# A change to a kernel

A Trainium2 kernel in Tile. Each change is traced through the code before it is run; then its result is given, and at the end why.

## The inputs

From the reference program:

~~~python
D_MODEL = 1024
BATCH = 1
SEQ = 256
DEPTH = 2
N_EVEN = (DEPTH + 1) // 2
N_ODD = DEPTH // 2
HEAD_DIM = 64
ATT_HEADS = D_MODEL // (2 * HEAD_DIM)
ATT_WIDTH = ATT_HEADS * HEAD_DIM
ROPE_DIM = HEAD_DIM // 4
ROPE_THETA = 500000.0
DILATED_BRANCHES = ((128, 1), (512, 4), (2048, 16))
ATT_BLOCK = 128
NEG_INF = -1e30
SSM_WIDTH = D_MODEL - ATT_WIDTH
SSM_GROUP = 16
SSM_GROUPS = SSM_WIDTH // SSM_GROUP
SSM_STATE = 64
EVEN_IN = 3 * ATT_WIDTH + SSM_WIDTH
LRU_WIDTH = D_MODEL
LRU_BLOCKS = 4
LRU_BLOCK_DIM = LRU_WIDTH // LRU_BLOCKS
CONV_WIDTH = 4
RG_C = 8.0
FFN_HIDDEN = -(-8 * D_MODEL // (3 * 256)) * 256
NORM_EPS = 1e-6
GRID_W = 64
ROPE_THETA_2 = 10000.0
Q_BLOCK = 128
EPS = 1e-6
N_MIXERS = 2
N_MEM = 256
MEM_HEADS = 4
MEM_HEAD_DIM = 128
MEM_W = MEM_HEADS * MEM_HEAD_DIM
MLA_HEADS = 8
MLA_Q_RANK = 384
MLA_KV_RANK = 256
MLA_NOPE = 128
MLA_ROPE = 64
MLA_V = 128
MLA_IN_W = MLA_Q_RANK + MLA_KV_RANK + MLA_ROPE
GQA_HEADS = 8
GQA_KV_HEADS = 2
GQA_HEAD_DIM = 128
def setup_inputs(seed=0):
    out = dict(first_inputs(seed))
    for name, value in second_inputs(seed + 1).items():
        if name != "x":
            out[name + "_2"] = value
    return out
def setup_inputs(seed=0):
    import zlib
    import numpy as np
    out = dict(_drawn_inputs(seed))
    spreads = {}
    factors = {'s5_a_re': 8.0,
     'rg_conv_b': 2.902,
     'rg_b_r': 8.0,
     'rg_b_i': 8.0,
     'mem_norm_2': 8.0,
     'norm_mix_2': 6.133,
     'memq_norm_2': 8.0,
     'memk_norm_2': 8.0,
     'mla_q_a_norm_2': 8.0,
     'mla_kv_a_norm_2': 8.0,
     'mla_q_norm_2': 8.0,
     'mla_k_norm_2': 8.0,
     'gqa_q_norm_2': 8.0,
     'gqa_k_norm_2': 8.0}
    for name, (base, spread) in spreads.items():
        noise = np.random.default_rng([zlib.crc32(name.encode()), seed]).standard_normal(out[name].shape)
        drawn = base * np.exp(spread * noise) if base else spread * noise
        out[name] = __import__('jax').numpy.asarray(drawn.astype(out[name].dtype))
    for name, factor in factors.items():
        out[name] = (out[name] * factor).astype(out[name].dtype)
    return out
~~~

## The kernel

This version passes the check below. Parts that the changes do not touch are left out, as marked.

~~~python
import math
from contextlib import ExitStack, contextmanager
import concourse.bass as bass
import concourse.tile as tile
from concourse import mybir
from concourse._compat import with_exitstack
from concourse.masks import make_identity
F32 = mybir.dt.float32
F32R = mybir.dt.float32r
I32 = mybir.dt.int32
AF = mybir.ActivationFunctionType
ALU = mybir.AluOpType
AX = mybir.AxisListType
PSUM = bass.MemoryType.PSUM
P = 128
D = 1024
KD = D // P
FF = 2816
EPS = 1e-6
HALVES = (0, 1)
# ... lines 21 to 35 left out
COLS = {}
# ... lines 37 to 51 left out
class Operand:
    def __init__(self, net, K):
        self.net, self.K = net, K
# ... lines 55 to 59 left out
    def span(self, h, k, n=1):
        q, at = self.quad(k), (k % 4) * P
        return q[:, 0, h, at : at + n * P], q[:, 1, h, at : at + n * P]
# ... lines 63 to 65 left out
class Net:
    def __init__(self, ctx, tc, ins, plan):
# ... lines 68 to 73 stand in the diff
        self.wsp = e(tc.tile_pool(name="wsp", bufs=6))
        self.bigs = e(tc.tile_pool(name="bigs", bufs=10))
        self.slots = e(tc.tile_pool(name="slots", bufs=13))
        self.keep = e(tc.tile_pool(name="keep", bufs=4))
# ... lines 78 to 86 left out
    def slot(self, dt=F32):
        return self.slots.tile([P, 512], dt, name=self.name("s"), tag="slot")
    def big(self, dt=F32):
        return self.bigs.tile([P, 2048], dt, name=self.name("b"), tag="big")
# ... lines 91 to 93 left out
    def bank(self):
        return self.mm.tile([P, 512], F32, name=self.name("pm"), tag="pm")
    def tbank(self):
        return self.tr.tile([P, 512], F32, name=self.name("pt"), tag="pt")
    def junkt(self):
        return self.junk.tile([P, 512], F32, name=self.name("j"), tag="j")
    def col(self, name, i=0, n=1):
        at, _ = COLS[name]
        return self.cpk[:, at + i : at + i + n]
# ... lines 103 to 106 left out
    def add(self, out, a, b):
        return self.tt(out, a, b, ALU.add)
    def sub(self, out, a, b):
        return self.tt(out, a, b, ALU.subtract)
    def ts(self, out, a, s1, op0, s2=None, op1=None):
        if op1 is None:
            return self.nc.vector.tensor_scalar(out=out, in0=a, scalar1=s1, scalar2=None, op0=op0)
        return self.nc.vector.tensor_scalar(out=out, in0=a, scalar1=s1, scalar2=s2, op0=op0, op1=op1)
    def stt(self, out, a, s, b, op0, op1):
        return self.nc.vector.scalar_tensor_tensor(out=out, in0=a, scalar=s, in1=b, op0=op0, op1=op1)
    def act(self, out, a, func=AF.Copy, **kw):
        if func == AF.Copy and not isinstance(kw.get("scale", 1.0), float):
            func = AF.Identity
# ... lines 120 to 127 stand in the diff
        while i < len(specs):
            group, n = [], 0
            while i < len(specs) and n + specs[i][3] - specs[i][2] <= 1024:
                w = specs[i][3] - specs[i][2]
                group.append((n, w, specs[i]))
                n += w
                i += 1
            raw = self.wraw.tile([P, 1024], F32, name=self.name("wr"), tag="wr")
            src = self.ins["wall"][self.wall_at : self.wall_at + P * n]
            self.nc.sync.dma_start(out=raw[:, :n], in_=src.rearrange("(p f) -> p f", p=P))
            self.plan.append((self.wall_at, n, [g[2] for g in group]))
            self.wall_at += P * n
            hi = self.wsp.tile([P, 1024], F32R, name=self.name("wh"), tag="wh")
            lo = self.wsp.tile([P, 1024], F32R, name=self.name("wl"), tag="wl")
            self.act(hi[:, :n], raw[:, :n])
            self.sub(lo[:, :n], raw[:, :n], hi[:, :n].bitcast(F32))
            out += [(hi[:, at : at + w], lo[:, at : at + w]) for at, w, _ in group]
        return out
    def mm3(self, out, xs, ws, first, last):
        (xh, xl), (wh, wl) = xs, ws
# ... lines 148 to 161 stand in the diff
        self.ts(za.bitcast(I32), si, -1, ALU.mult, RSQRT_SEED, ALU.add)
        z, y = za, zb
        for _ in range(3):
            if n == 1:
                self.stt(e, z, w, z, ALU.mult, ALU.mult)
# ... lines 167 to 172 left out
    def sumsq(self, src, width, scale=None):
        parts = []
        for a in src:
            s = self.sm()
            self.act(self.junkt()[:, : a.shape[1]], a, AF.Square, scale=math.sqrt(0.5 / width), accum_out=s)
            parts.append(s)
        w = self.sm()
        if len(parts) == 1:
            self.ts(w, parts[0], 0.5 * EPS, ALU.add)
# ... lines 182 to 194 stand in the diff
            self.act(hi, src[:, : n * P])
            self.sub(lo, src[:, : n * P], hi.bitcast(F32))
        else:
            for i in range(n):
                s = slice(i * P, (i + 1) * P)
                self.act(hi[:, s], src[:, s], scale=gains[i])
                self.stt(lo[:, s], src[:, s], gains[i], hi[:, s].bitcast(F32), ALU.mult, ALU.subtract)
    def gains(self, name):
        return [self.col(name, i) for i in range(COLS[name][1])]
    def residual(self, X, h, ps, post, gains, last=False):
        x = self.x[h]
        halfs = [x[:, 0:512], x[:, 512:1024]]
        if post is not None:
            w = self.sumsq(ps, D)
            mg = []
            for c in (0, 1):
                m = self.slot()
# ... lines 212 to 227 stand in the diff
        for c in (0, 1):
            t = self.slot()
            self.nc.sync.dma_start(out=t, in_=self.ins["gpost"][i, :, c * 512 : (c + 1) * 512])
            tiles.append(t)
        return tiles
    def ffn(self, X, r, gate, up, g_at, u_at, down, post, gains, last=False):
        nc = self.nc
        HT = Operand(self, FF // P)
        for c0 in range(0, FF, 512):
            c1 = min(c0 + 512, FF)
            n = c1 - c0
            if n == 512:
                wg = self.weights([(gate, k * P, g_at + c0, g_at + c1) for k in range(KD)])
                wu = self.weights([(up, k * P, u_at + c0, u_at + c1) for k in range(KD)])
            else:
                both = self.weights(
                    [s for k in range(KD) for s in ((gate, k * P, g_at + c0, g_at + c1), (up, k * P, u_at + c0, u_at + c1))]
# ... lines 245 to 260 stand in the diff
            ks = range(k0, min(k0 + 2, KF - tail))
            ws = self.weights([(down, k * P, c * 512, c * 512 + 512) for k in ks for c in (0, 1)])
            for i, k in enumerate(ks):
                for h in HALVES:
                    for c in (0, 1):
                        self.mm3(acc[h][c], HT.span(h, k), ws[2 * i + c], k == 0, False)
        ks = range(KF - tail, KF)
        ws = self.weights([(down, k * P, c * 512, c * 512 + 512) for k in ks for c in (0, 1)])
        X, R = Operand(self, KD), [None, None]
        for h in HALVES:
            for i, k in enumerate(ks):
                for c in (0, 1):
# ... lines 273 to 279 stand in the diff
        def sink(h, ps):
            acc[h].append(ps)
# ... lines 282 to 288 stand in the diff
        self.ts(tmp, tmp, ROUND, ALU.subtract)
        for c in (TWO_PI_1, TWO_PI_2, TWO_PI_3):
            self.stt(ang, tmp, -c, ang, ALU.mult, ALU.add)
        self.ts(ang, ang, SIN_MAX, ALU.min, -SIN_MAX, ALU.max)
        self.act(sin, ang, AF.Sin)
# ... lines 294 to 315 stand in the diff
            for h in HALVES:
                job[0](s3[:, h], h)
            scale = job[1]
            m, l, rl = self.sm(2), self.sm(2), self.sm(2)
            self.nc.vector.tensor_reduce(out=m, in_=s3, axis=AX.X, op=ALU.max)
            if isinstance(scale, float):
                self.ts(m, m, -scale, ALU.mult)
            else:
                for h in HALVES:
                    self.stt(m[:, h : h + 1], m[:, h : h + 1], -1.0, scale[h], ALU.mult, ALU.mult)
            p3 = self.slot().rearrange("p (h k) -> p h k", h=2)
            for h in HALVES:
                self.act(
                    p3[:, h], s3[:, h], AF.Exp, bias=m[:, h : h + 1],
                    scale=scale if isinstance(scale, float) else scale[h], accum_out=l[:, h : h + 1],
                )
# ... lines 332 to 342 stand in the diff
            hi, lo = (t.rearrange("p (a q) -> p a q", a=2) for t in Y.span(h, k, 2))
            self.act(hi, v[:, :, h], scale=scale)
            if scale == 1.0:
                self.sub(lo, v[:, :, h], hi.bitcast(F32))
            else:
# ... lines 348 to 357 stand in the diff
        v = t.rearrange("p (n d) -> p n d", n=nh)
        self.mul(v, v, f.unsqueeze(2).to_broadcast([P, nh, dh]))
    def memory_kv(self, i):
        X, R = self.memory_operand()
        KT = [self.keep.tile([P, 512], F32, name=self.name("mk"), tag="mk") for _ in range(2)]
        V = [self.keep.tile([P, 512], F32, name=self.name("mk"), tag="mk") for _ in range(2)]
        def k_sink(h, ps):
            ke = self.slot()
# ... lines 366 to 380 stand in the diff
        self.linear(X, f"w_mem_kv{i}", 512, 1024, v_sink)
        return KT, V
    def q_mem_sink(self, i, r, state):
        state["q"], state["s"] = [None, None], [None, None]
        def sink(h, ps):
            qe = self.slot()
            self.act(qe, ps, scale=r[h])
            rs = self.rsqrt(self.head_sumsq(qe, 4, 128), 4)
# ... lines 389 to 409 stand in the diff
        tmp, out = self.slot(), self.slot()
        n = nh * dh
        v = t[:, :n].rearrange("p (n d) -> p n d", n=nh)
        o = out[:, :n].rearrange("p (n d) -> p n d", n=nh)
        self.mul(o, v, C.unsqueeze(1).to_broadcast([P, nh, dh]))
# ... lines 415 to 427 left out
        X = Operand(self, KD)
# ... lines 429 to 434 left out
    def memory_operand(self):
        X, R = self.first_operand("memT", "mem_norm"), []
        for h in HALVES:
            rows = [self.slot() for _ in range(2)]
# ... lines 439 to 442 left out
    def s5_setup(self):
# ... lines 444 to 453 left out
        self.act(rho4, xr, AF.Exp, scale=4.0)
        s1, c1, tmp, tmp2 = cst(), cst(), cst(), cst()
# ... lines 456 to 491 left out
        src = {n: sb[:, i * 512 : (i + 1) * 512] for i, n in enumerate(("b_re", "b_im", "c_re", "c_im"))}
        def wide(outr, outi, x, f):
            p1, p2 = self.slot(), self.slot()
# ... lines 495 to 520 left out
        for r, a in enumerate((a1, a2, a3, a4)):
            p1, p2 = self.slot(), self.slot()
# ... lines 523 to 550 left out
        while m < 64:
            sub = m // 32 + 1
# ... lines 553 to 572 left out
    def s5_states(self, U2):
        H = []
        v = lambda t: t.rearrange("p (b j) -> p b j", b=8)
        for g in (0, 1):
# ... lines 577 to 589 left out
            G = []
# ... lines 591 to 609 left out
    def s5_out(self, U2, H, Y):
        ytm = [self.slot(), self.slot()]
        for g in (0, 1):
            ps = self.bank()
            for b in range(8):
# ... lines 615 to 619 left out
                self.mmul(o, self.CA[1][:, w], H[g][1][:, j], False, True)
            y2 = self.slot()
            self.act(y2, ps, AF.Gelu_apprx_tanh)
            for h in HALVES:
                t = self.slot()
                self.nc.vector.tensor_copy(t[:, 0:256].rearrange("p (b j) -> p b j", b=8), y2.rearrange("p (b j) -> p b j", b=8)[:, :, h * 32 : h * 32 + 32])
                self.nc.vector.transpose(ytm[h][:, g * 256 : (g + 1) * 256], t[:, 0:256])
# ... lines 627 to 635 stand in the diff
                    pt[:, g * 256 : (g + 1) * 256].rearrange("p (k q) -> p k q", k=2),
                )
        for g in (0, 1):
            self.heads_out(YS, 2 * g, yf[g])
        ws = self.weights([("w_glu", k * P, 0, 512) for k in range(4)])
        for g in (0, 1):
            ps = self.bank()
            for m in (0, 1):
# ... lines 644 to 649 stand in the diff
                    self.mmul(o, wh[:, w], yl, False, False)
                    self.mmul(o, wl[:, w], yh, False, k == 3)
            th = self.slot()
            self.act(th, ps, AF.Tanh, scale=0.5)
            self.stt(th, th, 1.0, yf[g], ALU.add, ALU.mult)
            self.heads_out(Y, 4 + 2 * g, th, 0.5)
# ... lines 656 to 668 left out
    def even_mixer(self, X, R):
# ... lines 670 to 679 left out
        bias = self.const.tile([P, 512], F32, name="dil_bias")
# ... lines 681 to 691 left out
        self.linear(X, "ev_w_in", 1536, 2048, u_sink)
        self.s5_setup()
# ... lines 694 to 716 stand in the diff
        self.linear(X, "ev_w_in", 0, 512, q_sink)
# ... lines 718 to 724 stand in the diff
    def dilated_attention(self, qT, kT, vz, bias, Y):
        nc = self.nc
        def soft(ps, nh, nk, b):
            p = self.slot()
            p3 = p.rearrange("p (n k) -> p n k", n=nh)
            m, l, rl = self.sm(nh), self.sm(nh), self.sm(nh)
            self.add(p3, ps.rearrange("p (n k) -> p n k", n=nh), b.unsqueeze(1).to_broadcast([P, nh, nk]))
            nc.vector.tensor_reduce(out=m, in_=p3, axis=AX.X, op=ALU.max)
            self.ts(m, m, -1.0, ALU.mult)
            for n in range(nh):
                self.act(p3[:, n], p3[:, n], AF.Exp, bias=m[:, n : n + 1], accum_out=l[:, n : n + 1])
            nc.vector.reciprocal(rl, l)
# ... lines 737 to 742 stand in the diff
            rows = slice(e * 64, e * 64 + 64)
            for i in range(4):
                self.mmul(
                    ps[:, i * P : (i + 1) * P], qT[0][rows, i * P : (i + 1) * P],
                    kT[i // 2][rows, (i % 2) * 256 : (i % 2) * 256 + P], True, True,
                )
            p0.append(soft(ps, 4, P, bias[:, 0:P]))
        for g in (0, 1):
            po = self.bank()
            for e in (0, 1):
                ps = self.bank()
                rows = slice(e * 64, e * 64 + 64)
                for j in (0, 1):
                    self.mmul(
                        ps[:, j * 256 : (j + 1) * 256], qT[1][rows, (2 * g + j) * P : (2 * g + j + 1) * P],
                        kT[g][rows, j * 256 : (j + 1) * 256], True, True,
# ... lines 759 to 776 stand in the diff
        m4, hbr, hbi, e, s, s2 = (self.const.tile([P, 8], F32, name=n) for n in ("m4", "hbr", "hbi", "lru_e", "lru_s", "lru_s2"))
        self.stt(e, lam, -1.0, lam, ALU.mult, ALU.max)
        self.act(e, e, AF.Exp, scale=-1.0)
        self.ts(s, e, 2.0, ALU.add)
# ... lines 781 to 789 left out
        self.ts(s, s, 4.0, ALU.mult)
        self.stt(m4, e, -8.0, s, ALU.mult, ALU.add)
        self.ts(hbr, self.col("b_r", 0, 8), 0.5, ALU.mult)
        self.ts(hbi, self.col("b_i", 0, 8), 0.5, ALU.mult)
        v8 = lambda t: t.rearrange("p (k t) -> p k t", k=8)
        xb, xc = v8(self.big()), v8(self.big())
        def x_sink(c):
# ... lines 797 to 830 stand in the diff
                for m in (0, 1):
                    o = ps[:, m * 256 : (m + 1) * 256]
                    w = slice(q * 256 + m * P, q * 256 + (m + 1) * P)
                    for k in (0, 1):
                        wh, wl = ws[k]
                        xh, xl = v8(XH)[:, 2 * b + k], v8(XL)[:, 2 * b + k]
                        self.mmul(o, wh[:, w], xh, k == 0, False)
                        self.mmul(o, wh[:, w], xl, False, False)
# ... lines 839 to 844 stand in the diff
            self.ts(la[:, n], ta[:, n], 1.0, ALU.add, m4[:, n : n + 1], ALU.mult)
        for n in range(8):
# ... lines 847 to 851 left out
        for n in range(0, 8, 2):
            s = slice(n, n + 2)
            self.stt(ti[:, s], ti[:, s], 1.0, xc[:, s], ALU.add, ALU.mult)
            self.stt(la[:, s], ta[:, s], 1.0, la[:, s], ALU.add, ALU.mult)
# ... lines 856 to 867 stand in the diff
                        y[:, i * P : (i + 1) * P].rearrange("p (r j) -> p r j", r=4),
                        pt[:, i * P : (i + 1) * P].rearrange("p (r j) -> p r j", r=4),
                        hs[:, 4 * c + i, h * P : (h + 1) * P].rearrange("p (j r) -> p r j", r=4),
                    )
                self.parts(Y, h, 4 * c, y, 4)
        return self.project_out(Y, "od_w_out", 2, "ffn_pre1")
    def rope_tables(self, src, dim, nq):
# ... lines 875 to 887 left out
    def mla_layer(self, X, R):
        tabs = self.rope_tables("rope64", 64, 8)
        CQ, CKV = Operand(self, 3), Operand(self, 2)
        rq, rkv = [None, None], [None, None]
        kpT = self.slot()
        Y = Operand(self, 12)
# ... lines 894 to 900 left out
        kv_latent = latent(CKV, rkv, 2, "kv_a")
        def kv_sink(h, ps):
# ... lines 903 to 905 left out
            rs = self.rsqrt(self.sumsq([z[:, 0:64]], 64), 1)
# ... lines 907 to 915 stand in the diff
        self.linear(X, "mla_w_in", 704, 1216, self.q_mem_sink(0, R, mem))
        qT, kT, V = self.big(), self.big(), self.big()
# ... lines 918 to 963 stand in the diff
        qT, kT, V = self.big(), self.slot(), self.slot()
        head = lambda T, n: T.rearrange("p (n t) -> p n t", n=n)
        qs = [[None, None], [None, None]]
        def kv_sink(h, ps):
            t = self.slot()
            self.act(t[:, 0:256], ps[:, 0:256], scale=R[h])
# ... lines 970 to 979 stand in the diff
                self.act(t, ps, scale=R[h])
                rs, sc = self.rsqrt(self.head_sumsq(t, 4, 128), 4), self.sm(4)
# ... lines 982 to 991 stand in the diff
        for c in (0, 1):
            self.linear(X, "gqa_w_in", c * 512, c * 512 + 512, q_sink(c))
        self.linear(X, "gqa_w_in", 1536, 2048, self.q_mem_sink(1, R, mem))
# ... lines 995 to 1005 stand in the diff
        c = self.const
# ... lines 1007 to 1010 left out
        self.x = [c.tile([P, D], F32, name=f"x{h}") for h in HALVES]
        for h in HALVES:
            nc.sync.dma_start(out=self.x[h], in_=ins["x"][h])
        X = self.first_operand("xT", "mix_pre0")
        R = [self.rsqrt(self.sumsq([self.x[h][:, 0:512], self.x[h][:, 512:1024]], D), 1) for h in HALVES]
        X, R = self.even_mixer(X, R)
        self.dump("x_a", X, R)
        X, R = self.ffn(X, R, "gate0", "up0", 0, 0, "down0", 1, "mix_pre1")
        self.dump("x_b", X, R)
        X, R = self.odd_mixer(X, R)
        self.dump("x_c", X, R)
        X, R = self.ffn(X, R, "gate1", "up1", 0, 0, "down1", 3, "mix2_0")
        self.dump("x_d", X, R)
        X, R = self.mla_layer(X, R)
        self.dump("x_e", X, R)
        X, R = self.ffn(X, R, "gu2_0", "gu2_0", 0, FF, "down2_0", None, "mix2_1")
        self.dump("x_f", X, R)
        X, R = self.gqa_layer(X, R)
# ... lines 1029 to 1056 left out
def _shape_constants(order):
# ... lines 1058 to 1063 left out
    bias = np.zeros((P, 512), np.float32)
# ... lines 1065 to 1084 left out
    for name, shape in _INS.items():
# ... lines 1086 to 1094 left out
def _arrays(a, plan):
    import numpy as np
    order = _token_order()
    bias, inv, axial = _shape_constants(order)
# ... lines 1099 to 1124 left out
    for at, n, group in plan:
        dst = wall[at : at + P * n].reshape(P, n)
        o = 0
        for m, r0, c0, c1 in group:
# ... lines 1129 to 1165 left out
    mem = a["mem_2"][0]
# ... lines 1167 to 1170 left out
    post = np.stack([a["norm_mix_post"][0], a["norm_ffn_post"][0], a["norm_mix_post"][1], a["norm_ffn_post"][1]])
# ... lines 1172 to 1188 left out
    for dim, gq, gk in (
        (64, a["mla_q_norm_2"][0, 128:], a["mla_k_norm_2"][0, 128:]),
        (128, a["gqa_q_norm_2"][0], a["gqa_k_norm_2"][0]),
    ):
        cos, sin = axial[dim]
        rows = [cos[:P], sin[:P], cos[P:], sin[P:]]
# ... lines 1195 to 1198 left out
~~~

## The check

Each version is built for the chip and then run in the instruction-level simulator with its race detector on. The run must end, and the outputs must be finite and agree with the reference within bounds. A version can fail by a data race, a semaphore race, a deadlock, NaN or inf, wrong values, a read of memory that it has not written, or a refusal by the build. The simulator fills memory that was never written with NaN and refuses most reads of bytes that still belong to an earlier tile. Tile gives a tile its slot at its first write; tiles of one tag take their slots in the order in which the code first writes them, while other ready work may be reordered; a deadlock over slots is found when the kernel is built.

## Change 1, to the kernel above

~~~diff
--- before.py
+++ after.py
@@ -68,6 +68,9 @@
         self.tc, self.nc, self.ins, self.plan = tc, tc.nc, ins, plan
         self.n = 0
         self.wall_at = 0
+        self.pe_time = 0.0
+        self.pending = []
+        self.running = False
         e = ctx.enter_context
         self.const = e(tc.tile_pool(name="const", bufs=1))
         self.wraw = e(tc.tile_pool(name="wraw", bufs=5))
@@ -120,8 +123,38 @@
         return self.nc.scalar.activation(out, a, func, **kw)
     def mmul(self, out, lhsT, rhs, start, stop):
         self.nc.tensor.matmul(out, lhsT, rhs, start=start, stop=stop)
+        n = 1
+        for d in rhs.shape[1:]:
+            n *= d
+        self.pe_time += max(n, 256) / 2400.0 if rhs.dtype == F32R else n / 600.0
     def transpose(self, out, a):
         self.nc.tensor.transpose(out, a, self.ident)
+        self.pe_time += 0.107
+    def later(self, delay, fn, writes=()):
+        self.pending.append((self.pe_time + delay, fn, set(writes)))
+    def poll(self, due=None):
+        if self.running:
+            return
+        now = self.pe_time if due is None else due
+        ready = [x for x in self.pending if x[0] <= now]
+        if ready:
+            self.pending = [x for x in self.pending if x[0] > now]
+            self.emit(sorted(ready, key=lambda x: x[0]))
+    def emit(self, items):
+        was, self.running = self.running, True
+        for _, fn, _ in items:
+            fn()
+        self.running = was
+    def need(self, *keys):
+        keys = set(keys)
+        while any(x[2] & keys for x in self.pending):
+            last = max(i for i, x in enumerate(self.pending) if x[2] & keys)
+            items, self.pending = self.pending[: last + 1], self.pending[last + 1 :]
+            self.emit(items)
+    def flush(self):
+        while self.pending:
+            items, self.pending = self.pending, []
+            self.emit(items)
     def weights(self, specs):
         out = []
         i = 0
@@ -148,14 +181,21 @@
         self.mmul(out, xh, wh, first, False)
         self.mmul(out, xh, wl, False, False)
         self.mmul(out, xl, wh, False, last)
-    def linear(self, X, mat, c0, c1, sink, halves=HALVES, row0=0):
-        K = X.K
-        ws = self.weights([(mat, row0 + k * P, c0, c1) for k in range(K)])
-        for h in halves:
-            ps = self.bank()[:, : c1 - c0]
-            for k in range(K):
-                self.mm3(ps, X.span(h, k), ws[k], k == 0, k == K - 1)
-            sink(h, ps)
+        self.poll()
+    def group(self, X, h, ws, n, order=None):
+        order = list(range(X.K)) if order is None else order
+        ps = None
+        for k in order:
+            self.need((X, h, k))
+            if ps is None:
+                ps = self.bank()[:, :n]
+            self.mm3(ps, X.span(h, k), ws[k], k == order[0], k == order[-1])
+        return ps
+    def linear(self, X, mat, c0, c1, sink, order=None):
+        order = list(range(X.K)) if order is None else order
+        ws = dict(zip(order, self.weights([(mat, k * P, c0, c1) for k in order])))
+        for h in HALVES:
+            sink(h, self.group(X, h, ws, c1 - c0, order))
     def rsqrt(self, w, n):
         si, za, zb, e = self.sm(n, I32), self.sm(n), self.sm(n), self.sm(n)
         self.ts(si, w.bitcast(I32), 1, ALU.logical_shift_right)
@@ -182,13 +222,19 @@
         else:
             self.ts(w, parts[0], parts[1], ALU.add, 0.5 * EPS, ALU.add)
         return w
-    def to_features(self, X, h, k0, slices, gains=None):
+    def to_features(self, X, h, k0, slices, gains=None, delay=2.0):
         for g in range(0, len(slices), 4):
-            part = slices[g : g + 4]
-            ps = self.tbank()
-            for i, a in enumerate(part):
-                self.transpose(ps[:, i * P : (i + 1) * P], a)
-            self.parts(X, h, k0 + g, ps, len(part), None if gains is None else gains[g : g + 4])
+            def go(g=g, part=slices[g : g + 4]):
+                ps = self.tbank()
+                for i, a in enumerate(part):
+                    self.transpose(ps[:, i * P : (i + 1) * P], a)
+                self.parts(X, h, k0 + g, ps, len(part), None if gains is None else gains[g : g + 4])
+            self.later(delay + 0.1 * g, go, [(X, h, k0 + k) for k in range(g, min(g + 4, len(slices)))])
+    def transpose4(self, slices):
+        pt = self.tbank()
+        for i, a in enumerate(slices):
+            self.transpose(pt[:, i * P : (i + 1) * P], a)
+        return pt
     def parts(self, X, h, k, src, n, gains=None):
         hi, lo = X.span(h, k, n)
         if gains is None:
@@ -212,16 +258,18 @@
                 self.mul(m, ps[c], post[c])
                 mg.append(m)
             r = self.rsqrt(w, 1)
+            delay = 6.0
             for c in (0, 1):
                 self.stt(halfs[c], mg[c], r, halfs[c], ALU.mult, ALU.add)
         else:
+            delay = 2.0
             for c in (0, 1):
                 self.add(halfs[c], ps[c], halfs[c])
         if last:
             for c in (0, 1):
                 self.nc.sync.dma_start(out=self.ins["out"][h, :, c * 512 : (c + 1) * 512], in_=halfs[c])
             return None
-        self.to_features(X, h, 0, [x[:, k * P : (k + 1) * P] for k in range(KD)], self.gains(gains))
+        self.to_features(X, h, 0, [x[:, k * P : (k + 1) * P] for k in range(KD)], self.gains(gains), delay)
         return self.rsqrt(self.sumsq(halfs, D), 1)
     def load_post(self, i):
         tiles = []
@@ -245,16 +293,14 @@
                 )
                 wg, wu = both[0::2], both[1::2]
             for h in HALVES:
-                G, U = self.bank()[:, :n], self.bank()[:, :n]
-                for ps, ws in ((G, wg), (U, wu)):
-                    for k in range(KD):
-                        self.mm3(ps, X.span(h, k), ws[k], k == 0, k == KD - 1)
+                G, U = self.group(X, h, wg, n), self.group(X, h, wu, n)
                 s, t = self.slot(), self.slot()
                 self.act(s[:, :n], G, AF.Silu, scale=r[h])
                 self.stt(t[:, :n], U, r[h], s[:, :n], ALU.mult, ALU.mult)
                 self.to_features(HT, h, c0 // P, [t[:, i * P : (i + 1) * P] for i in range(n // P)])
         gp = None if post is None else self.load_post(post)
         KF = FF // P
+        self.flush()
         acc = {h: [self.bank(), self.bank()] for h in HALVES}
         tail = 6
         for k0 in range(0, KF - tail, 2):
@@ -273,7 +319,7 @@
                     self.mm3(acc[h][c], HT.span(h, k), ws[2 * i + c], False, k == KF - 1)
             R[h] = self.residual(X, h, acc[h], gp, gains, last)
         return X, R
-    def project_out(self, Y, mat, post, gains):
+    def project_out(self, Y, mat, post, gains, order=None):
         gp = None if post is None else self.load_post(post)
         acc = {h: [] for h in HALVES}
         X, R = Operand(self, KD), [None, None]
@@ -282,7 +328,7 @@
             if len(acc[h]) == 2:
                 R[h] = self.residual(X, h, acc[h], gp, gains)
         for c in (0, 1):
-            self.linear(Y, mat, c * 512, c * 512 + 512, sink)
+            self.linear(Y, mat, c * 512, c * 512 + 512, sink, order)
         return X, R
     def sincos(self, ang, sin, cos, tmp):
         self.ts(tmp, ang, 1.0 / (2.0 * math.pi), ALU.mult, ROUND, ALU.add)
@@ -294,22 +340,22 @@
         self.stt(tmp, ang, -1.0, ang, ALU.mult, ALU.max)
         self.ts(tmp, tmp, -1.0, ALU.mult, 0.5 * math.pi, ALU.add)
         self.act(cos, tmp, AF.Sin)
-    def attention(self, jobs, depth=2):
-        late, po = [], [None]
+    def attention(self, jobs, Y):
+        po = [None]
         def finish(i, p3, job):
             if i % 2 == 0:
                 po[0] = self.bank()
-            out = po[0][:, (i % 2) * 256 : (i % 2 + 1) * 256]
-            pt = self.tbank()
-            for kt in (0, 1):
-                for h in HALVES:
-                    self.transpose(pt[:, (kt * 2 + h) * P : (kt * 2 + h + 1) * P], p3[:, h, kt * P : (kt + 1) * P])
+            bank = po[0]
+            out = bank[:, (i % 2) * 256 : (i % 2 + 1) * 256]
+            pt = self.transpose4([p3[:, h, kt * P : (kt + 1) * P] for kt in (0, 1) for h in HALVES])
             pT = self.slot()
             self.act(pT, pt)
-            for kt in (0, 1):
-                self.mmul(out, job[2](kt), pT[:, kt * 256 : (kt + 1) * 256], kt == 0, kt == 1)
-            if i % 2:
-                job[3](po[0])
+            def values():
+                for kt in (0, 1):
+                    self.mmul(out, job[2](kt), pT[:, kt * 256 : (kt + 1) * 256], kt == 0, kt == 1)
+                if i % 2:
+                    self.heads_out(Y, job[3] - 1, bank)
+            self.later(0.8, values, [(Y, h, job[3] - j) for h in HALVES for j in range(i % 2 + 1)])
         for i, job in enumerate(jobs):
             ps = self.bank()
             s3 = ps.rearrange("p (h k) -> p h k", h=2)
@@ -332,11 +378,8 @@
             self.nc.vector.reciprocal(rl, l)
             for h in HALVES:
                 self.ts(p3[:, h], p3[:, h], rl[:, h : h + 1], ALU.mult)
-            late.append((i, p3, job))
-            if len(late) > depth:
-                finish(*late.pop(0))
-        for x in late:
-            finish(*x)
+            self.later(3.0, lambda i=i, p3=p3, job=job: finish(i, p3, job), [(Y, h, job[3] - j) for h in HALVES for j in range(i % 2 + 1)])
+            self.poll()
     def heads_out(self, Y, k, src, scale=1.0):
         v = src.rearrange("p (a h q) -> p a h q", a=2, h=2)
         for h in HALVES:
@@ -348,10 +391,14 @@
                 self.stt(lo, v[:, :, h], scale, hi.bitcast(F32), ALU.mult, ALU.subtract)
     def head_sumsq(self, src, nh, dh):
         sq, w = self.junkt(), self.sm(nh)
-        self.act(sq[:, : nh * dh], src, AF.Square, scale=math.sqrt(0.5 / dh))
-        self.nc.vector.tensor_reduce(
-            out=w, in_=sq[:, : nh * dh].rearrange("p (n d) -> p n d", n=nh), axis=AX.X, op=ALU.add
-        )
+        if nh <= 4:
+            for i in range(nh):
+                self.act(sq[:, :dh], src[:, i * dh : (i + 1) * dh], AF.Square, scale=math.sqrt(0.5 / dh), accum_out=w[:, i : i + 1])
+        else:
+            self.act(sq[:, : nh * dh], src, AF.Square, scale=math.sqrt(0.5 / dh))
+            self.nc.vector.tensor_reduce(
+                out=w, in_=sq[:, : nh * dh].rearrange("p (n d) -> p n d", n=nh), axis=AX.X, op=ALU.add
+            )
         self.ts(w, w, 0.5 * EPS, ALU.add)
         return w
     def scale_heads(self, t, f, nh, dh):
@@ -366,15 +413,15 @@
             self.act(ke, ps, scale=R[h])
             rs = self.rsqrt(self.head_sumsq(ke, 4, 128), 4)
             self.scale_heads(ke, rs, 4, 128)
-            pt = self.tbank()
-            for n in range(4):
-                self.transpose(pt[:, n * P : (n + 1) * P], ke[:, n * P : (n + 1) * P])
-            for j in (0, 1):
-                self.act(
-                    KT[j].rearrange("p (n t) -> p n t", n=2)[:, :, h * P : (h + 1) * P],
-                    pt[:, j * 256 : (j + 1) * 256].rearrange("p (n t) -> p n t", n=2),
-                    scale=self.col(f"memk{i}"),
-                )
+            def go():
+                pt = self.transpose4([ke[:, n * P : (n + 1) * P] for n in range(4)])
+                for j in (0, 1):
+                    self.act(
+                        KT[j].rearrange("p (n t) -> p n t", n=2)[:, :, h * P : (h + 1) * P],
+                        pt[:, j * 256 : (j + 1) * 256].rearrange("p (n t) -> p n t", n=2),
+                        scale=self.col(f"memk{i}"),
+                    )
+            self.later(5.0, go, [("mem_kv", i)])
         def v_sink(h, ps):
             self.act(V[h], ps, scale=R[h])
         self.linear(X, f"w_mem_kv{i}", 0, 512, k_sink)
@@ -389,21 +436,22 @@
             sc = self.sm(4)
             self.ts(sc, rs, 128.0 ** -0.5, ALU.mult)
             state["s"][h] = sc
-            pt = self.tbank()
-            for n in range(4):
-                self.transpose(pt[:, n * P : (n + 1) * P], qe[:, n * P : (n + 1) * P])
-            qT = self.slot()
-            self.act(qT, pt, scale=self.col(f"memq{i}"))
-            state["q"][h] = qT
+            def go():
+                pt = self.transpose4([qe[:, n * P : (n + 1) * P] for n in range(4)])
+                qT = self.slot()
+                self.act(qT, pt, scale=self.col(f"memq{i}"))
+                state["q"][h] = qT
+            self.later(1.0, go, [("mem_q", i)])
         return sink
-    def memory_jobs(self, state, kv, Y, k0):
+    def memory_jobs(self, i, state, kv, k0):
         KT, V = kv
         def job(n):
             def scores(o, h):
+                self.need(("mem_kv", i), ("mem_q", i))
                 k = KT[n // 2][:, (n % 2) * 256 : (n % 2 + 1) * 256]
                 self.mmul(o, state["q"][h][:, n * P : (n + 1) * P], k, True, True)
             scale = [state["s"][h][:, n : n + 1] for h in HALVES]
-            return scores, scale, lambda kt: V[kt][:, n * P : (n + 1) * P], lambda po: self.heads_out(Y, k0 + n - 1, po)
+            return scores, scale, lambda kt: V[kt][:, n * P : (n + 1) * P], k0 + n
         return [job(n) for n in range(4)]
     def axial(self, t, C, S, nh, dh):
         q = dh // 4
@@ -627,9 +675,7 @@
         YS = Operand(self, 4)
         yf = [self.slot(), self.slot()]
         for h in HALVES:
-            pt = self.tbank()
-            for k in range(4):
-                self.transpose(pt[:, k * P : (k + 1) * P], ytm[h][:, k * P : (k + 1) * P])
+            pt = self.transpose4([ytm[h][:, k * P : (k + 1) * P] for k in range(4)])
             for g in (0, 1):
                 self.act(
                     yf[g].rearrange("p (k q) -> p k q", k=2)[:, :, h * P : (h + 1) * P],
@@ -644,6 +690,7 @@
                 o = ps[:, m * 256 : (m + 1) * 256].rearrange("p (h q) -> p h q", h=2)
                 w = slice((2 * g + m) * P, (2 * g + m + 1) * P)
                 for k in range(4):
+                    self.need(*[(YS, h, k) for h in HALVES])
                     yh, yl = YS.both(k)
                     wh, wl = ws[k]
                     self.mmul(o, wh[:, w], yh, k == 0, False)
@@ -694,23 +741,21 @@
         qk_big = self.big()
         qT, kT = ([qk_big[:, i * 512 : (i + 1) * 512] for i in ij] for ij in ((0, 1), (2, 3)))
         vz = [self.slot(), self.slot()]
-        def qk(h, ps):
+        def qk(h, ps, out):
             t = self.slot()
             self.act(t, ps, scale=R[h])
             self.rope(h, t)
-            pt = self.tbank()
-            for i in range(4):
-                self.transpose(pt[:, i * P : (i + 1) * P], t[:, i * P : (i + 1) * P])
-            return pt
+            self.later(3.0, lambda: out(self.transpose4([t[:, i * P : (i + 1) * P] for i in range(4)])), ["qk"])
         def q_sink(h, ps):
-            self.act(qT[h], qk(h, ps), scale=0.125)
+            qk(h, ps, lambda pt: self.act(qT[h], pt, scale=0.125))
         def k_sink(h, ps):
-            pt = qk(h, ps)
-            for g in (0, 1):
-                self.act(
-                    kT[g].rearrange("p (i t) -> p i t", i=2)[:, :, h * P : (h + 1) * P],
-                    pt[:, g * 256 : (g + 1) * 256].rearrange("p (i t) -> p i t", i=2),
-                )
+            def out(pt):
+                for g in (0, 1):
+                    self.act(
+                        kT[g].rearrange("p (i t) -> p i t", i=2)[:, :, h * P : (h + 1) * P],
+                        pt[:, g * 256 : (g + 1) * 256].rearrange("p (i t) -> p i t", i=2),
+                    )
+            qk(h, ps, out)
         def v_sink(h, ps):
             self.act(vz[h], ps, scale=R[h])
         self.linear(X, "ev_w_in", 512, 1024, k_sink)
@@ -718,7 +763,7 @@
         self.linear(X, "ev_w_in", 1024, 1536, v_sink)
         H = self.s5_states(U2)
         Y = Operand(self, KD)
-        self.mem_kv = self.memory_kv(0)
+        self.need("qk")
         self.dilated_attention(qT, kT, vz, bias, Y)
         self.s5_out(U2, H, Y)
         return self.project_out(Y, "ev_w_out", 0, "ffn_pre0")
@@ -737,6 +782,20 @@
             for n in range(nh):
                 self.ts(p3[:, n], p3[:, n], rl[:, n : n + 1], ALU.mult)
             return p3
+        def finish(g, e, j, p0, p1, po):
+            i = 2 * g + j
+            rows = slice(e * 64, e * 64 + 64)
+            pt = self.transpose4([p0[:, i], p1[:, j, 0:P], p1[:, j, P:256]])
+            pT = self.slot()
+            self.act(pT[:, 0:384], pt[:, 0:384])
+            o = po[rows, j * 256 : (j + 1) * 256]
+            hd = slice((2 * i + e) * 64, (2 * i + e) * 64 + 64)
+            def values():
+                self.mmul(o, vz[0][:, hd], pT[:, 0:256], True, False)
+                self.mmul(o[:, P:256], vz[1][:, hd], pT[:, 256:384], False, True)
+                if e == 1 and j == 1:
+                    self.heads_out(Y, 2 * g, po)
+            self.later(0.8, values, [(Y, h, 2 * g + b) for h in HALVES for b in (0, 1)])
         p0 = []
         for e in (0, 1):
             ps = self.bank()
@@ -759,18 +818,10 @@
                     )
                 p1 = soft(ps, 2, 256, bias[:, 256:512])
                 for j in (0, 1):
-                    i = 2 * g + j
-                    pt = self.tbank()
-                    self.transpose(pt[:, 0:P], p0[e][:, i])
-                    self.transpose(pt[:, P : 2 * P], p1[:, j, 0:P])
-                    self.transpose(pt[:, 2 * P : 3 * P], p1[:, j, P:256])
-                    pT = self.slot()
-                    self.act(pT[:, 0:384], pt[:, 0:384])
-                    o = po[rows, j * 256 : (j + 1) * 256]
-                    hd = slice((2 * i + e) * 64, (2 * i + e) * 64 + 64)
-                    self.mmul(o, vz[0][:, hd], pT[:, 0:256], True, False)
-                    self.mmul(o[:, P:256], vz[1][:, hd], pT[:, 256:384], False, True)
-            self.heads_out(Y, 2 * g, po)
+                    self.later(
+                        4.0, lambda a=(g, e, j, p0[e], p1, po): finish(*a), [(Y, h, 2 * g + b) for h in HALVES for b in (0, 1)]
+                    )
+                self.poll()
     def odd_mixer(self, X, R):
         nc = self.nc
         lam = self.col("lam", 0, 8)
@@ -797,34 +848,37 @@
             def sink(h, ps):
                 t = self.slot()
                 self.act(t, ps, scale=R[h])
-                pt = self.tbank()
-                for i in range(4):
-                    self.transpose(pt[:, i * P : (i + 1) * P], t[:, i * P : (i + 1) * P])
-                for i in range(4):
-                    self.act(
-                        xb[:, 4 * c + i, h * P : (h + 1) * P].rearrange("p (j r) -> p r j", r=4),
-                        pt[:, i * P : (i + 1) * P].rearrange("p (r j) -> p r j", r=4),
-                    )
+                def go():
+                    pt = self.transpose4([t[:, i * P : (i + 1) * P] for i in range(4)])
+                    for i in range(4):
+                        self.act(
+                            xb[:, 4 * c + i, h * P : (h + 1) * P].rearrange("p (j r) -> p r j", r=4),
+                            pt[:, i * P : (i + 1) * P].rearrange("p (r j) -> p r j", r=4),
+                        )
+                self.later(1.0, go, [("xb", c)])
             return sink
+        XH, XL = self.big(F32R), self.big(F32R)
+        def conv(c):
+            self.need(("xb", c))
+            for k in range(4 * c, 4 * c + 4):
+                w = [self.col("conv_w", 8 * i + k) for i in range(4)]
+                self.act(xc[:, k], xb[:, k], AF.Identity, scale=w[3], bias=self.col("conv_b", k))
+                for lag in (1, 2, 3):
+                    self.stt(xc[:, k, lag:], xb[:, k, : 256 - lag], w[3 - lag], xc[:, k, lag:], ALU.mult, ALU.add)
+                self.act(v8(XH)[:, k], xc[:, k])
+                self.sub(v8(XL)[:, k], xc[:, k], v8(XH)[:, k].bitcast(F32))
         for c in (0, 1):
             self.linear(X, "od_w_in", c * 512, c * 512 + 512, x_sink(c))
-        XH, XL = self.big(F32R), self.big(F32R)
-        for k in range(8):
-            w = [self.col("conv_w", 8 * i + k) for i in range(4)]
-            self.act(xc[:, k], xb[:, k], AF.Identity, scale=w[3], bias=self.col("conv_b", k))
-            for lag in (1, 2, 3):
-                self.stt(xc[:, k, lag:], xb[:, k, : 256 - lag], w[3 - lag], xc[:, k, lag:], ALU.mult, ALU.add)
-            self.act(v8(XH)[:, k], xc[:, k])
-            self.sub(v8(XL)[:, k], xc[:, k], v8(XH)[:, k].bitcast(F32))
+            self.later(2.0, lambda c=c: conv(c), [("xc", c)])
         gz = [[self.slot(), self.slot()] for _ in HALVES]
         def gate_sink(c):
             def sink(h, ps):
                 self.act(gz[h][c], ps, AF.Gelu_apprx_tanh, scale=R[h])
             return sink
-        for c in (0, 1):
-            self.linear(X, "od_w_in", 1024 + c * 512, 1536 + c * 512, gate_sink(c))
+        self.linear(X, "od_w_in", 1024, 1536, gate_sink(0))
         ta, ti = v8(self.big()), v8(self.big())
         for b in range(4):
+            self.need(("xc", b // 2))
             ws = self.weights([("rg", b * 256 + k * P, 0, 512) for k in (0, 1)])
             for q, (dst, bias) in enumerate(((ta, hbr), (ti, hbi))):
                 ps = self.bank()
@@ -839,6 +893,7 @@
                         self.mmul(o, wl[:, w], xh, False, k == 1)
                     n = 2 * b + m
                     self.act(dst[:, n], o, AF.Tanh, scale=0.5, bias=bias[:, n : n + 1])
+        self.linear(X, "od_w_in", 1536, 2048, gate_sink(1))
         hs = v8(self.big())
         la = v8(self.big())
         for n in range(8):
@@ -856,12 +911,11 @@
             self.mul(ti[:, s], ti[:, s], la[:, s])
             for k in (n, n + 1):
                 nc.vector.tensor_tensor_scan(out=hs[:, k], data0=ta[:, k], data1=ti[:, k], initial=0.0, op0=ALU.mult, op1=ALU.add)
+        self.mem_kv = self.memory_kv(0)
         Y = Operand(self, KD)
         for h in HALVES:
             for c in (0, 1):
-                pt = self.tbank()
-                for i in range(4):
-                    self.transpose(pt[:, i * P : (i + 1) * P], gz[h][c][:, i * P : (i + 1) * P])
+                pt = self.transpose4([gz[h][c][:, i * P : (i + 1) * P] for i in range(4)])
                 y = self.slot()
                 for i in range(4):
                     self.mul(
@@ -907,9 +961,7 @@
             self.ts(z[:, 0:64], z[:, 0:64], rs, ALU.mult)
             t = self.axial(z, *tabs["k", h], 1, 64)
             self.nc.vector.tensor_copy(t[:, 64:128], t[:, 0:64])
-            pt = self.tbank()
-            self.transpose(pt[:, 0:P], t[:, 0:P])
-            self.act(kpT[:, h * P : (h + 1) * P], pt[:, 0:P])
+            self.later(6.0, lambda: self.act(kpT[:, h * P : (h + 1) * P], self.transpose4([t[:, 0:P]])[:, 0:P]), ["kpe"])
         self.linear(X, "mla_w_in", 0, 384, latent(CQ, rq, 3, "q_a"))
         self.linear(X, "mla_w_in", 384, 704, kv_sink)
         mem = {}
@@ -918,46 +970,45 @@
         qpT = [self.slot(), self.slot()]
         V3 = V.rearrange("p (t d) -> p t d", t=2)
         head = lambda T: T.rearrange("p (n t) -> p n t", n=8)
-        def nope_sink(T, rz, gain, n0):
+        def nope_sink(T, rz, gain, n0, key):
             def sink(h, ps):
                 t = self.slot()
                 self.act(t, ps, scale=rz[h])
                 self.scale_heads(t, self.rsqrt(self.head_sumsq(t, 4, 128), 4), 4, 128)
-                pt = self.tbank()
-                for i in range(4):
-                    self.transpose(pt[:, i * P : (i + 1) * P], t[:, i * P : (i + 1) * P])
-                self.act(
-                    head(T)[:, n0 : n0 + 4, h * P : (h + 1) * P], pt.rearrange("p (n t) -> p n t", n=4), scale=self.col(gain)
-                )
+                def go():
+                    pt = self.transpose4([t[:, i * P : (i + 1) * P] for i in range(4)])
+                    self.act(
+                        head(T)[:, n0 : n0 + 4, h * P : (h + 1) * P], pt.rearrange("p (n t) -> p n t", n=4), scale=self.col(gain)
+                    )
+                self.later(5.0, go, [(key, n0)])
             return sink
         def rope_sink(h, ps):
             t = self.slot()
             self.act(t, ps, scale=rq[h])
             self.scale_heads(t, self.rsqrt(self.head_sumsq(t, 8, 64), 8), 8, 64)
             t = self.axial(t, *tabs["q", h], 8, 64)
-            pt = self.tbank()
-            for i in range(4):
-                self.transpose(pt[:, i * P : (i + 1) * P], t[:, i * P : (i + 1) * P])
-            self.act(qpT[h], pt)
+            self.later(7.0, lambda: self.act(qpT[h], self.transpose4([t[:, i * P : (i + 1) * P] for i in range(4)])), ["qpe"])
         def v_sink(c):
             def sink(h, ps):
                 self.act(V3[:, h, c * 512 : (c + 1) * 512], ps, scale=rkv[h])
             return sink
+        self.linear(CKV, "w_kv_b", 0, 512, nope_sink(kT, rkv, "k_nope", 0, "k"))
         self.linear(CQ, "w_q_b", 1024, 1536, rope_sink)
-        for c in (0, 1):
-            self.linear(CQ, "w_q_b", c * 512, c * 512 + 512, nope_sink(qT, rq, "q_nope", 4 * c))
-            self.linear(CKV, "w_kv_b", c * 512, c * 512 + 512, nope_sink(kT, rkv, "k_nope", 4 * c))
+        self.linear(CQ, "w_q_b", 0, 512, nope_sink(qT, rq, "q_nope", 0, "q"))
+        self.linear(CKV, "w_kv_b", 512, 1024, nope_sink(kT, rkv, "k_nope", 4, "k"))
+        self.linear(CQ, "w_q_b", 512, 1024, nope_sink(qT, rq, "q_nope", 4, "q"))
         for c in (0, 1):
             self.linear(CKV, "w_kv_b", 1024 + c * 512, 1536 + c * 512, v_sink(c))
         def job(n):
             def scores(o, h):
+                self.need("kpe", "qpe", ("k", n // 4 * 4), ("q", n // 4 * 4))
                 e = slice((n % 2) * 64, (n % 2) * 64 + 64)
                 self.mmul(o, head(qT)[:, n, h * P : (h + 1) * P], head(kT)[:, n], True, False)
                 self.mmul(o, qpT[h][e, (n // 2) * P : (n // 2 + 1) * P], kpT[e, 0:256], False, True)
-            return scores, 192.0 ** -0.5, lambda kt: V3[:, kt, n * P : (n + 1) * P], lambda po: self.heads_out(Y, n - 1, po)
-        self.attention(self.memory_jobs(mem, self.mem_kv, Y, 8) + [job(n) for n in range(8)])
+            return scores, 192.0 ** -0.5, lambda kt: V3[:, kt, n * P : (n + 1) * P], n
+        self.attention(self.memory_jobs(0, mem, self.mem_kv, 8) + [job(n) for n in range(8)], Y)
         self.mem_kv = self.memory_kv(1)
-        return self.project_out(Y, "w_out2_0", None, "ffn2_0")
+        return self.project_out(Y, "w_out2_0", None, "ffn2_0", [8, 9, 10, 11, 0, 1, 2, 3, 4, 5, 6, 7])
     def gqa_layer(self, X, R):
         tabs = self.rope_tables("rope128", 128, 8)
         Y = Operand(self, 12)
@@ -970,10 +1021,10 @@
             self.act(V[:, h * 256 : (h + 1) * 256], ps[:, 256:512], scale=R[h])
             self.scale_heads(t[:, 0:256], self.rsqrt(self.head_sumsq(t[:, 0:256], 2, 128), 2), 2, 128)
             t = self.axial(t, *tabs["k", h], 2, 128)
-            pt = self.tbank()
-            for i in (0, 1):
-                self.transpose(pt[:, i * P : (i + 1) * P], t[:, i * P : (i + 1) * P])
-            self.act(head(kT, 2)[:, :, h * P : (h + 1) * P], pt[:, 0:256].rearrange("p (n t) -> p n t", n=2))
+            def go():
+                pt = self.transpose4([t[:, i * P : (i + 1) * P] for i in (0, 1)])
+                self.act(head(kT, 2)[:, :, h * P : (h + 1) * P], pt[:, 0:256].rearrange("p (n t) -> p n t", n=2))
+            self.later(6.0, go, ["gk"])
         def q_sink(c):
             def sink(h, ps):
                 t = self.slot()
@@ -982,10 +1033,10 @@
                 self.ts(sc, rs, 128.0 ** -0.5, ALU.mult)
                 qs[c][h] = sc
                 t = self.axial(t, *tabs["q", h], 4, 128)
-                pt = self.tbank()
-                for i in range(4):
-                    self.transpose(pt[:, i * P : (i + 1) * P], t[:, i * P : (i + 1) * P])
-                self.act(head(qT, 8)[:, 4 * c : 4 * c + 4, h * P : (h + 1) * P], pt.rearrange("p (n t) -> p n t", n=4))
+                def go():
+                    pt = self.transpose4([t[:, i * P : (i + 1) * P] for i in range(4)])
+                    self.act(head(qT, 8)[:, 4 * c : 4 * c + 4, h * P : (h + 1) * P], pt.rearrange("p (n t) -> p n t", n=4))
+                self.later(4.0, go, [("gq", c)])
             return sink
         mem = {}
         self.linear(X, "gqa_w_in", 1024, 1536, kv_sink)
@@ -995,11 +1046,12 @@
         def job(n):
             g = n // 4
             def scores(o, h):
+                self.need("gk", ("gq", g))
                 self.mmul(o, head(qT, 8)[:, n, h * P : (h + 1) * P], head(kT, 2)[:, g], True, True)
             scale = [qs[g][h][:, n % 4 : n % 4 + 1] for h in HALVES]
             v = lambda kt: V[:, kt * 256 + g * P : kt * 256 + (g + 1) * P]
-            return scores, scale, v, lambda po: self.heads_out(Y, n - 1, po)
-        self.attention([job(n) for n in range(8)] + self.memory_jobs(mem, self.mem_kv, Y, 8))
+            return scores, scale, v, n
+        self.attention([job(n) for n in range(8)] + self.memory_jobs(1, mem, self.mem_kv, 8), Y)
         return self.project_out(Y, "w_out2_1", None, "ffn2_1")
     def run(self):
         nc, ins = self.nc, self.ins
~~~

### Trace

1. Hunks in order.
- `__init__`, `mmul`, `transpose`: `pe_time`, `pending`, `running`; new `later/poll/emit/need/flush`. Python only.
- `mm3` polls. `group` calls `need((X,h,k))` and takes a `pm` bank; `linear` gains `order`.
- `to_features`: deferred transposes (`pt`) and `parts` into an Operand; `transpose4`.
- `residual`: delays 2.0 or 6.0.
- `ffn`: `group` for G and U, `flush()` before four `acc` banks.
- `project_out`: `order`.
- `attention`: `finish` at +3.0, `values` at +0.8; tags `pm`, `pt`, `slot`.
- `head_sumsq`: per-head `accum_out` for nh<=4.
- `memory_kv`, `q_mem_sink`, `memory_jobs`: keys `("mem_kv",i)`, `("mem_q",i)`.
- `s5_out`: `need` on YS.
- `even_mixer`: deferred `qk`; `memory_kv(0)` removed.
- `dilated_attention`: deferred `finish` and `values`.
- `odd_mixer`: deferred xb and conv, `gate_sink(1)` moved, `memory_kv(0)` added; tag `big`.
- `mla_layer`, `gqa_layer`: deferred transposes, reordered linears, `order`.

2. Mechanics. `need` emits the list prefix up to the last match and loops, so a `values` queued by `finish` under the same keys is also emitted. `poll` removes ready items from `pending`, sorts them by due time and emits them. A `need` called inside one of them cannot see the others of that batch.

3. Is conv sorted ahead of its xb writer? In `linear(... x_sink(c))` the h=1 sink queues `go` at T+1.0, then `later(2.0, conv)` at T+2.0 with no matmul between. Sorted order gives `go` first. If conv arrives through `need(("xc",..))`, the prefix holds `go` earlier in list order. Both orders write `xb` before conv reads it. For b=2, `need(("xc",1))` precedes the XH/XL reads.

4. Late binding. `to_features` binds `g`, `part` as defaults. `values` closes over `bank`, `out`, `pT`, local to each `finish` call. `kv_sink`'s lambda closes over `t` and `h` of that call, and `t` is not rebound after. Dilated binds `a=(g,e,j,p0[e],p1,po)`. Each closure sees its own tiles.

5. Does the delayed transpose of `x` see a later residual? `x[h]` is next written in a residual at the end of the following block. Before then, `group` has needed every `(X,h,k)`, k=0..7, which emits both `go` items. The `dump` body is left out; it follows `return X, R` while X writers are pending.

6. Attention order. `finish(i)` due times rise with i, since each job adds fp32 matmuls (256/600 = 0.43 each). `finish(0)` sets `po[0]`, `finish(1)` reuses it, `finish(2)` takes a new one. `values(0)` writes columns 0:256 with kt=0 start, kt=1 stop; `values(1)` then 256:512 and `heads_out(Y, job[3]-1, bank)`. Each group is closed inside one closure, so no start falls in an open group; the Trainium skill, PSUM — Partial Sum Buffer, says a start clears bits, not data. `values(0)` is queued first and due first. MLA keys: job 1 is memory n=1, `job[3]`=9, keys 9 and 8, `heads_out` at 8 over span 2. Parity of i equals parity of n in both layers. `order` [8..11,0..7] sets start on k=8, stop on k=7, with `ws` a dict by k.

7. Dilated. `finish` items for j=0,1 share a due time; the stable sort keeps j order. The last `values` (e=1,j=1) runs `heads_out(Y,2g,po)` after the other three are emitted. `project_out` needs `(Y,h,0..3)`. `need("qk")` precedes the first read of qT, kT.

8. `head_sumsq`: four ScalarE `Square` ops write the same junk columns and `w[:, i:i+1]`; `sumsq` uses the same form with its own tile. All nh columns are written before `ts(w, w, ...)`. nh=8 keeps the reduce. In the gqa `kv_sink`, nh=2, dh=128 slices 0:128 and 128:256 of a 256-wide source.

9. `slot` pressure, 13 buffers, in `odd_mixer`. First-write order binds. Before: `memory_kv(0)` ran in `even_mixer`. Now it runs while `gz` (4 slots) is live until the transposes after it. `memory_kv` adds, beside what `first_operand` takes in lines left out, `rows` 2 per half (released after their sumsq; those lines are left out) and `ke` 2: about 4+4+2 = 10 without those of `first_operand`, under 13. The `go` for `ke` h=1 is due +5.0; `v` linear's 48 fp32r matmuls of 512/2400 = 0.21 give about 10, so it is polled there.

10. `big` pressure, 10 buffers. xb, xc, XH, XL, ta, ti, hs, la are 8 tiles. `Operand.quad` is left out; `span` indexes `[:, 2, 2, 512]`, 2048 columns per 4 k, the shape of `big`. X has K=8, 2 quads. In the passing code X's last reader is the gate linear, before ta and ti: peak xb, xc, XH, XL, X = 6, then xc, XH, XL, ta, ti. Now X lives to `gate_sink(1)`: X 2, xc, XH, XL, ta, ti = 7, xb freed after conv(1). Then X, XH, XL free; hs, la join: xc, ta, ti, hs, la = 5. `memory_operand` adds 2, Y adds 2: at most 9. The PE order is gate1, memory, gz transposes; memory X waits on no later instruction. Under 10.

11. `mla_layer` bigs: X 2, CQ 1, CKV 1, Y 3 (written later), qT, kT, V 3. X dies after the mem-q linear. With attention: qT, kT, V, Y 3, then `memory_kv(1)` 2 while values are pending: 8, then project_out X 2: 10 at most, and the memory X is dead by then. It fits.

12. `keep`, 4 buffers, tag `mk`. `memory_kv(1)` writes its four tiles after attention. The old KT readers are the scores of jobs 0..3, all emitted. The old V readers are `values(0..3)`, due within about 4 of their jobs; eight MLA jobs add at least 8×4×0.43 = 13.7, with a poll after each. They are emitted before the new V write, so no slot waits on a later instruction.

13. `slot` in MLA attention. Live: kpT, qpT 2, mem qT 2 (to job 3); the lines of the rope tables are left out. A memory job advances 0.85, so 3.0 spans about 4 jobs: p3 up to 4 or 5 against 3 before, plus pT 1 or 2. Total about 5+5+2 = 12, tables not counted. Earlier phase: kpT, mem qT 2, qpT 2, t and axial tiles pending: CKV halves advance 1.3 each, so k t 2 stay live into the rope linear with t, tmp, out. The table count cannot be formed. GQA: kT, V, mem qT 2, p3 5, pT 2 = 11.

14. `pm` banks; `bufs` is left out, `ffn` holds four plus needs `flush` first. Dilated: `po[0]` is now first written after g=1 scores may begin, `po[1]` lives into `s5_out`. Pending there: polls occur only in `mm3`, which `s5_out` does not show, so `po[1]` is first written in `project_out`. Slots pending over `s5_out`: vz 2, p0 2, p1 up to 4.

15. That count. Dilated time: p0 scores 8×128/600 = 1.7, each (g,e) 0.85. The first finish is due 4.0 after (0,0); the last poll is 2.55 later. No finish is emitted, so vz 2, p0 2, p1 4 = 8 slots stay live through `s5_out`. Its `need` names YS keys, and `heads_out` writes YS directly, so nothing pending matches. `s5_out` needs ytm 2, y2, t, then yf 2 while ytm is read, then th. H tiles from `s5_states` (G lines left out) are live to the g=1 matmuls; their width is 8×64 = 512, the slot shape, up to 4. Then 8+4 = 12; y2, t and ytm[0] must coexist, with H[0] freed giving 10+3 = 13, then ytm[1] needs ytm[0], t, ytm[1], y2 having been copied into t: 13 again. ytm[0] and ytm[1] are held until g=1; H[1] waits on PE matmuls of g=1, which need only a bank, so they can free H[1]. That gives 8+4 = 12 for g=1, and 8+ytm 2+yf 2 = 12. It fits by one, unless U2 sits in slots; U2 dies with the same matmuls. During dilated itself, if U2 sits in slots: H 4, U2 1 or 2, vz 2, p 6 = 13 or 14. At 14 the last `p` waits on readers behind it only through `s5_out` matmuls, which PE can run, but order of first writes allows that.

16. Forecast. Needs cover the printed reads. The tightest point is `slot` use across dilated and `s5_out`, 12 to 14 of 13 depending on unseen lines; a build deadlock is possible, not shown certain. The riskiest new access is the Y read in `project_out`, closed by `self.need((X, h, k))`. A pass is slightly ahead of deadlock.

Verdict before the run: it passes the check (chance of passing: 52 in 100).

### Result

The version passed the check.

## Why change 1 passed

A near version read memory that it had not written, or went out of bounds:

~~~text
RuntimeError: Attempt to read data for sbuf tensor b310_1380 (id: 243) accessed memory that's potentially conflicting with
  - b2_104 (line 93, id: 11)
~~~

From that version to this one:

~~~diff
--- before.py
+++ after.py
@@ -147,11 +147,13 @@
         self.running = was
     def need(self, *keys):
-        last = max((i for i, x in enumerate(self.pending) if x[2] & set(keys)), default=-1)
-        if last >= 0:
+        keys = set(keys)
+        while any(x[2] & keys for x in self.pending):
+            last = max(i for i, x in enumerate(self.pending) if x[2] & keys)
             items, self.pending = self.pending[: last + 1], self.pending[last + 1 :]
             self.emit(items)
     def flush(self):
-        items, self.pending = self.pending, []
-        self.emit(items)
+        while self.pending:
+            items, self.pending = self.pending, []
+            self.emit(items)
     def weights(self, specs):
         out = []
@@ -344,5 +346,6 @@
             if i % 2 == 0:
                 po[0] = self.bank()
-            out = po[0][:, (i % 2) * 256 : (i % 2 + 1) * 256]
+            bank = po[0]
+            out = bank[:, (i % 2) * 256 : (i % 2 + 1) * 256]
             pt = self.transpose4([p3[:, h, kt * P : (kt + 1) * P] for kt in (0, 1) for h in HALVES])
             pT = self.slot()
@@ -352,5 +355,5 @@
                     self.mmul(out, job[2](kt), pT[:, kt * 256 : (kt + 1) * 256], kt == 0, kt == 1)
                 if i % 2:
-                    self.heads_out(Y, job[3] - 1, po[0])
+                    self.heads_out(Y, job[3] - 1, bank)
             self.later(0.8, values, [(Y, h, job[3] - j) for h in HALVES for j in range(i % 2 + 1)])
         for i, job in enumerate(jobs):
@@ -376,5 +379,5 @@
             for h in HALVES:
                 self.ts(p3[:, h], p3[:, h], rl[:, h : h + 1], ALU.mult)
-            self.later(3.0, lambda i=i, p3=p3, job=job: finish(i, p3, job), [(Y, h, job[3]) for h in HALVES])
+            self.later(3.0, lambda i=i, p3=p3, job=job: finish(i, p3, job), [(Y, h, job[3] - j) for h in HALVES for j in range(i % 2 + 1)])
             self.poll()
     def heads_out(self, Y, k, src, scale=1.0):
~~~

The weakest place was two-level deferral. `finish` writes nothing into Y. It queues `values` with `self.later(0.8, values, ...)`, and of the two only `values` runs `heads_out`, the writer of their columns of Y. A consumer such as `group` must therefore drain both levels before `X.span(h, k)` is read. The line that does this is `while any(x[2] & keys for x in self.pending):`, together with the `finish` keys `job[3] - j`, which name both columns that `heads_out(Y, job[3] - 1, bank)` writes.

The near version ran `need` once. It emitted `finish`, returned with `values` freshly queued, and `mm3` read the Y quad before its writer was emitted. Its `finish` key `(Y, h, job[3])` also hid an odd job from a need on the even column. The message fits: `b310_1380`, a `big` tile, was read while its bytes belonged to `b2_104`. The message names neither the reader nor Y; the likely first site is `project_out` after `dilated_attention`, whose `finish` items were all pending.

The deciding rule comes from the code: deferred writers reach the program only through `poll`, `need` or `flush`. The refusal of a read of an earlier tile's bytes is the simulator's. `bank = po[0]` closes a second fault, a late read of a reassigned `po[0]` (not run alone). The pass settles nothing about the chip.

The trace in hindsight. The forecast was right. Step 2 decided it: `need` loops, so nested `values` are emitted; step 6 checked the keys, and step 4 the binding of `bank`.

Step 13's "CKV halves advance 1.3 each" holds: two k, three matmuls, 512/2400 each gives 1.28. Step 14 is false in "polls occur only in `mm3`": `attention` and `dilated_attention` also call `self.poll()`. Step 14 is also false in "`po[1]` lives into `s5_out`": by the count of step 15 no `finish` is emitted before `project_out`, so neither `po` tile is written, or holds a bank, during `s5_out`. Step 15's "8×128/600 = 1.7" and 2.55 recount correctly.

Steps 5, 9, 10, 11, 13, 14 and 15 rested on left-out lines (`dump`, `quad`, rope tables, `pm` bufs, H and U2 placement). The pass settles that `slot`, `big`, `keep` and `pm` counts build without deadlock; the feared 14 of 13 did not bind.

To carry over. When writes are deferred through a keyed queue and a deferred item queues the real writer, check that the drain before a read repeats until no item with the key remains, that every level carries all keys finally written, and that closures bind their tile when queued.
